# Final layer norm, last column block: reciprocal deviation kept in PSUM, and variance and mean work moved among the tensor, vector, scalar and Pool engines

A Trainium2 kernel in raw Bass, reviewed for correctness before it was run.

## The reference

~~~python
import math
import jax, jax.numpy as jnp
from jax import lax
import numpy as np
D_MODEL = 1024
BATCH = 1
SEQ = 1024
DEPTH = 1
DEC_BATCH = 8
DEC_SEQ = 1
PAST_LEN = 8192
PAGE_SIZE = 128
D_MIX = D_MODEL
D_HGRN = D_MIX // 2
D_S5 = D_MIX - D_HGRN
HGRN_HEAD_DIM = 128
HGRN_HEADS = D_HGRN // HGRN_HEAD_DIM
HGRN_CHUNK = 64
S5_GROUP_CH = 16
S5_GROUPS = D_S5 // S5_GROUP_CH
S5_STATE = 64
D_FF = ((8 * D_MODEL // 3 + 127) // 128) * 128
CONV_W = 3
D_IN_PROJ = 4 * D_HGRN + D_S5
ALPHA = (2 * DEPTH) ** 0.25
BETA = (8 * DEPTH) ** -0.25
LN_EPS = 1e-5
RMS_EPS = 1e-6
F_FLOOR = 1e-20
kernel_name = "hymba_hgrn2_s5_convffn_deepnorm_step"
def layer_norm(x, g, b):
    xf = x.astype(jnp.float32)
    mu = jnp.mean(xf, axis=-1, keepdims=True)
    xc = xf - mu
    var = jnp.mean(xc * xc, axis=-1, keepdims=True)
    return (xc * lax.rsqrt(var + LN_EPS) * g.astype(jnp.float32) + b.astype(jnp.float32)).astype(x.dtype)
def hgrn2_chunked(q, log_f, k, v, s0):
    B, T, H, DK = q.shape
    DV = v.shape[-1]
    c = min(HGRN_CHUNK, T)
    n = -(-T // c)
    pad = n * c - T
    def to_chunks(a):
        a = jnp.pad(a, ((0, 0), (0, pad), (0, 0), (0, 0)))
        return a.reshape(B, n, c, H, a.shape[-1]).transpose(1, 0, 2, 3, 4)
    causal = jnp.tril(jnp.ones((c, c), dtype=bool))[None, :, :, None, None]
    def step(S, inp):
        qc, lfc, kc, vc = inp
        b = jnp.cumsum(lfc, axis=1)
        diff = b[:, :, None] - b[:, None]
        decay = jnp.where(causal, jnp.exp(jnp.where(causal, diff, 0.0)), 0.0)
        scores = jnp.einsum('bthd,btshd,bshd->btsh', qc, decay, kc)
        o = (jnp.einsum('btsh,bshe->bthe', scores, vc)
             + jnp.einsum('bthd,bhde->bthe', qc * jnp.exp(b), S))
        b_last = b[:, -1]
        S_new = (jnp.exp(b_last)[..., None] * S
                 + jnp.einsum('bshd,bshe->bhde', kc * jnp.exp(b_last[:, None] - b), vc))
        return S_new, o
    S, o = lax.scan(step, s0, (to_chunks(q), to_chunks(log_f), to_chunks(k), to_chunks(v)))
    o = o.transpose(1, 0, 2, 3, 4).reshape(B, n * c, H, DV)[:, :T]
    return o, S
def hgrn2_mixer(q, fz, iv, g, lb, norm_g, s0):
    B, T, _ = q.shape
    f32 = jnp.float32
    fz32 = fz.astype(f32)
    lb32 = lb.astype(f32)
    f = lb32 + (1.0 - lb32) * jax.nn.sigmoid(fz32)
    log_f = jnp.log(jnp.maximum(f, F_FLOOR))
    k = (1.0 - lb32) * jax.nn.sigmoid(-fz32)
    heads = lambda a: a.reshape(B, T, HGRN_HEADS, HGRN_HEAD_DIM)
    o, s_new = hgrn2_chunked(heads(q.astype(f32)), heads(log_f), heads(k),
                             heads(iv.astype(f32)), s0.astype(f32))
    o = o * lax.rsqrt(jnp.mean(o * o, axis=-1, keepdims=True) + RMS_EPS) * norm_g.astype(f32)
    o = o.reshape(B, T, D_HGRN) * jax.nn.sigmoid(g.astype(f32))
    return o, s_new
def _complex_affine_combine(e1, e2):
    a1r, a1i, b1r, b1i = e1
    a2r, a2i, b2r, b2i = e2
    return (a2r * a1r - a2i * a1i,
            a2r * a1i + a2i * a1r,
            a2r * b1r - a2i * b1i + b2r,
            a2r * b1i + a2i * b1r + b2i)
def s5_mixer(u, lam_re, lam_im, log_dt, b_re, b_im, c_re, c_im, d_skip, w_glu, h_re0, h_im0):
    B, T, _ = u.shape
    f32 = jnp.float32
    u32 = u.astype(f32)
    ug = u32.reshape(B, T, S5_GROUPS, S5_GROUP_CH)
    lr = jnp.minimum(lam_re.astype(f32), -1e-4)
    li = lam_im.astype(f32)
    dt = jnp.exp(log_dt.astype(f32))[:, None]
    mag = jnp.exp(lr * dt)
    ab_re = mag * jnp.cos(li * dt)
    ab_im = mag * jnp.sin(li * dt)
    den = lr * lr + li * li
    nr = ab_re - 1.0
    coef_re = (nr * lr + ab_im * li) / den
    coef_im = (ab_im * lr - nr * li) / den
    br = b_re.astype(f32)
    bi = b_im.astype(f32)
    bb_re = coef_re[..., None] * br - coef_im[..., None] * bi
    bb_im = coef_re[..., None] * bi + coef_im[..., None] * br
    bu_re = jnp.einsum('btgj,gpj->tbgp', ug, bb_re)
    bu_im = jnp.einsum('btgj,gpj->tbgp', ug, bb_im)
    hr = h_re0.astype(f32)
    hi = h_im0.astype(f32)
    bu_re = bu_re.at[0].add(ab_re * hr - ab_im * hi)
    bu_im = bu_im.at[0].add(ab_re * hi + ab_im * hr)
    a_re = jnp.broadcast_to(ab_re, (T, 1, S5_GROUPS, S5_STATE))
    a_im = jnp.broadcast_to(ab_im, (T, 1, S5_GROUPS, S5_STATE))
    _, _, xr, xi = lax.associative_scan(_complex_affine_combine, (a_re, a_im, bu_re, bu_im), axis=0)
    y = (jnp.einsum('tbgp,gjp->btgj', xr, c_re.astype(f32))
         - jnp.einsum('tbgp,gjp->btgj', xi, c_im.astype(f32)))
    y = y.reshape(B, T, D_S5) + d_skip.astype(f32) * u32
    y = jax.nn.gelu(y, approximate=False)
    y = y * jax.nn.sigmoid(y @ w_glu.astype(f32))
    return y, xr[-1], xi[-1]
def conv_ffn(x, w_up, conv_w, conv_b, w_down, buf):
    T = x.shape[1]
    up = x @ w_up
    padded = jnp.concatenate([buf.astype(up.dtype), up], axis=1)
    h = conv_b + padded[:, 0:T] * conv_w[0]
    for j in range(1, CONV_W):
        h = h + padded[:, j:j + T] * conv_w[j]
    val, gate = jnp.split(h, 2, axis=-1)
    out = (jax.nn.silu(gate) * val) @ w_down
    return out, padded[:, -(CONV_W - 1):]
def trunk(x, s_hgrn, s_re, s_im, buf, params):
    (w_in, lb_logits, hgrn_norm_g, lam_re, lam_im, log_dt, b_re, b_im, c_re, c_im, d_skip,
     w_glu, w_out, ln1_g, ln1_b, w_up, conv_w, conv_b, w_down, ln2_g, ln2_b) = params
    sm = jax.nn.softmax(lb_logits.astype(jnp.float32), axis=0)
    lower_bounds = jnp.cumsum(sm, axis=0) - sm[0:1]
    new_h, new_re, new_im, new_buf = [], [], [], []
    for l in range(DEPTH):
        proj = x @ w_in[l]
        q, fz, iv, g, u = jnp.split(proj, [D_HGRN, 2 * D_HGRN, 3 * D_HGRN, 4 * D_HGRN], axis=-1)
        o_a, sa = hgrn2_mixer(q, fz, iv, g, lower_bounds[l], hgrn_norm_g[l], s_hgrn[l])
        o_b, sr, si = s5_mixer(u, lam_re[l], lam_im[l], log_dt[l], b_re[l], b_im[l],
                               c_re[l], c_im[l], d_skip[l], w_glu[l], s_re[l], s_im[l])
        mix = jnp.concatenate([o_a.astype(x.dtype), o_b.astype(x.dtype)], axis=-1) @ w_out[l]
        x = layer_norm(ALPHA * x + mix, ln1_g[l], ln1_b[l])
        ff, nb = conv_ffn(x, w_up[l], conv_w[l], conv_b[l], w_down[l], buf[l])
        x = layer_norm(ALPHA * x + ff, ln2_g[l], ln2_b[l])
        new_h.append(sa)
        new_re.append(sr)
        new_im.append(si)
        new_buf.append(nb)
    return x, jnp.stack(new_h), jnp.stack(new_re), jnp.stack(new_im), jnp.stack(new_buf)
def setup_inputs(seed: int = 0) -> dict:
    key = jax.random.key(seed)
    ks = jax.random.split(key, 32)
    f32 = jnp.float32
    nrm = lambda k, shape, s: jax.random.normal(k, shape, f32) * s
    lam_im_base = math.pi * jnp.arange(S5_STATE, dtype=f32)
    return {
        "x_prompt": nrm(ks[0], (BATCH, SEQ, D_MODEL), 1.0),
        "x_sample": nrm(ks[1], (DEC_BATCH, DEC_SEQ, D_MODEL), 1.0),
        "state_hgrn": nrm(ks[2], (DEPTH, DEC_BATCH, HGRN_HEADS, HGRN_HEAD_DIM, HGRN_HEAD_DIM), 0.5),
        "state_s5_re": nrm(ks[3], (DEPTH, DEC_BATCH, S5_GROUPS, S5_STATE), 0.5),
        "state_s5_im": nrm(ks[4], (DEPTH, DEC_BATCH, S5_GROUPS, S5_STATE), 0.5),
        "cache_ffn_conv": nrm(ks[5], (DEPTH, DEC_BATCH, CONV_W - 1, 2 * D_FF), 1.0),
        "w_in": nrm(ks[6], (DEPTH, D_MODEL, D_IN_PROJ), D_MODEL ** -0.5),
        "hgrn_lb_logits": nrm(ks[7], (DEPTH, D_HGRN), 0.1),
        "hgrn_norm_g": 1.0 + nrm(ks[8], (DEPTH, HGRN_HEAD_DIM), 0.02),
        "s5_lambda_re": -0.5 + nrm(ks[9], (DEPTH, S5_GROUPS, S5_STATE), 0.01),
        "s5_lambda_im": lam_im_base + nrm(ks[10], (DEPTH, S5_GROUPS, S5_STATE), 0.01),
        "s5_log_dt": jax.random.uniform(ks[11], (DEPTH, S5_GROUPS), f32,
                                        math.log(0.001), math.log(0.1)),
        "s5_b_re": nrm(ks[12], (DEPTH, S5_GROUPS, S5_STATE, S5_GROUP_CH), (2 * S5_GROUP_CH) ** -0.5),
        "s5_b_im": nrm(ks[13], (DEPTH, S5_GROUPS, S5_STATE, S5_GROUP_CH), (2 * S5_GROUP_CH) ** -0.5),
        "s5_c_re": nrm(ks[14], (DEPTH, S5_GROUPS, S5_GROUP_CH, S5_STATE), (2 * S5_STATE) ** -0.5),
        "s5_c_im": nrm(ks[15], (DEPTH, S5_GROUPS, S5_GROUP_CH, S5_STATE), (2 * S5_STATE) ** -0.5),
        "s5_d": nrm(ks[16], (DEPTH, D_S5), 1.0),
        "w_glu": nrm(ks[17], (DEPTH, D_S5, D_S5), D_S5 ** -0.5),
        "w_out": nrm(ks[18], (DEPTH, D_MIX, D_MODEL), BETA * D_MIX ** -0.5),
        "ln1_g": 1.0 + nrm(ks[19], (DEPTH, D_MODEL), 0.02),
        "ln1_b": nrm(ks[20], (DEPTH, D_MODEL), 0.01),
        "w_ffn_up": nrm(ks[21], (DEPTH, D_MODEL, 2 * D_FF), D_MODEL ** -0.5),
        "ffn_conv_w": nrm(ks[22], (DEPTH, CONV_W, 2 * D_FF), CONV_W ** -0.5),
        "ffn_conv_b": nrm(ks[23], (DEPTH, 2 * D_FF), 0.01),
        "w_ffn_down": nrm(ks[24], (DEPTH, D_FF, D_MODEL), BETA * D_FF ** -0.5),
        "ln2_g": 1.0 + nrm(ks[25], (DEPTH, D_MODEL), 0.02),
        "ln2_b": nrm(ks[26], (DEPTH, D_MODEL), 0.01),
    }
def reference(x_prompt, x_sample, state_hgrn, state_s5_re, state_s5_im, cache_ffn_conv,
              w_in, hgrn_lb_logits, hgrn_norm_g, s5_lambda_re, s5_lambda_im, s5_log_dt,
              s5_b_re, s5_b_im, s5_c_re, s5_c_im, s5_d, w_glu, w_out, ln1_g, ln1_b,
              w_ffn_up, ffn_conv_w, ffn_conv_b, w_ffn_down, ln2_g, ln2_b):
    params = (w_in, hgrn_lb_logits, hgrn_norm_g, s5_lambda_re, s5_lambda_im, s5_log_dt,
              s5_b_re, s5_b_im, s5_c_re, s5_c_im, s5_d, w_glu, w_out, ln1_g, ln1_b,
              w_ffn_up, ffn_conv_w, ffn_conv_b, w_ffn_down, ln2_g, ln2_b)
    bp = x_prompt.shape[0]
    f32 = jnp.float32
    zero_h = jnp.zeros((DEPTH, bp, HGRN_HEADS, HGRN_HEAD_DIM, HGRN_HEAD_DIM), f32)
    zero_s = jnp.zeros((DEPTH, bp, S5_GROUPS, S5_STATE), f32)
    zero_buf = jnp.zeros((DEPTH, bp, CONV_W - 1, 2 * D_FF), x_prompt.dtype)
    y_prompt, h_p, re_p, im_p, buf_p = trunk(x_prompt, zero_h, zero_s, zero_s, zero_buf, params)
    y_sample, h_s, re_s, im_s, buf_s = trunk(x_sample, state_hgrn, state_s5_re, state_s5_im,
                                             cache_ffn_conv, params)
    return (y_prompt, y_sample, h_p, re_p, im_p, buf_p, h_s, re_s, im_s, buf_s)
_drawn_inputs = setup_inputs
def setup_inputs(seed=0):
    import zlib
    import numpy as np
    out = dict(_drawn_inputs(seed))
    spreads = {}
    factors = {'hgrn_norm_g': 8.0,
     's5_lambda_re': 4.075,
     'ln1_g': 2.715,
     'ln1_b': 5.65,
     'ffn_conv_b': 8.0,
     'ln2_g': 2.804,
     'ln2_b': 5.605}
    for name, (base, spread) in spreads.items():
        noise = np.random.default_rng([zlib.crc32(name.encode()), seed]).standard_normal(out[name].shape)
        drawn = base * np.exp(spread * noise) if base else spread * noise
        out[name] = __import__('jax').numpy.asarray(drawn.astype(out[name].dtype))
    for name, factor in factors.items():
        out[name] = (out[name] * factor).astype(out[name].dtype)
    return out
~~~

## The kernel before

This version passed the check below.

Parts that the change does not touch are left out, as marked.

~~~python
import concourse.bass as bass
from concourse import mybir
from contextlib import ExitStack
F32 = mybir.dt.float32
F32R = mybir.dt.float32r
ALU = mybir.AluOpType
ACT = mybir.ActivationFunctionType
P = 128
D = 1024
KD = D // P
TP = 1024
NS = 8
T = TP + NS
NB = 3
CW = T // NB
HEADS = 4
CH = 128
NC = TP // CH
FF = 2816
JT = FF // P
G = 32
GC = G // HEADS
PR = GC // 2
SS = 64
L = 8
NL = TP // L
UC = NS + NL + NS
HC = NS + 1 + NL
ALPHA = 2.0 ** 0.25
LN_EPS = 1e-5
RMS_EPS = 1e-6
F_FLOOR = 1e-20
PARTS = [(0, 4), (4, 4), (8, 4), (12, 4), (16, 6)]
NK = max(n for _, n in PARTS[:-1])
QW = T // 4
# ... lines 36 to 38 left out
INV_TWO_PI = 0.15915494309189535
ROUND = 12582912.0
PI_SAFE = 3.1415925
U_N, F_N, GLU_N, OUT_N, FFN_N = 0, 4, 16, 20, 22
Y_GROUPS = [(0, 2, 4), (1, 3, 5), (6,), (7,)]
LEVELS = [1, 2, 4, 8, 16, 32, 64]
LAST = [(m, b) for m in range(2) for b in range(NB)] + [(m, b) for b in range(NB) for m in range(2, KD)]
HELD = 2 * NB
ACT_LEVEL = 6
HB = CH // 2
SB = CH // 4
LAST_BANKS = [3 * m + b for m, b in LAST[:HELD]]
SQ_SLOTS = 6
END = NB - 1
SHIFT_OF = 6
END_SQUARES = (6, 0, 1, 2, 3, 4, 5, 7)
END_POOL = (0, 1)
END_ACT = (2, 0, 3, 1, 4)
END_DVE = (5, 6, 7)
POOL_SCALED = (6, 7)
LOW_AFTER = 2
OUTS = [(m, b) for b in range(NB) for m in range(2, KD)]
AHEAD = [*range(HEADS, KD), *range(HEADS - 1)]
def unit_of(kind, h):
    return F_N + 3 * h + kind
DIRECT = (14, 15)
def rows_of(n):
    if n < GLU_N:
        return list(range(KD))
# ... lines 68 to 70 left out
PART = 1.32
Z_AFTER = {1: "z", 2: "zh", 3: "zl"}
LO_BEGIN, LO_END = 11, OUT_N + 2
LO_AFTER = 2
X_BUFS = 6
START = (3, 2)
WARM = 10
# ... lines 78 to 84 left out
SLOTS = [
# ... lines 86 to 90 left out
TAIL = "kt 1 kv 2 o save rload wh2 wl2 2 ms0 1 ms1 1 f30 m30 ms2 1 f31 l30 m31 f32 ahead p30 l31 m32 wh3 l32 p31 p32"
# ... lines 92 to 230 left out
ORDER = order()
# ... lines 232 to 249 left out
USES = bank_uses()
AHEAD_BANK = USES[("ms", HEADS - 1, 1)][0]
def out_bank(i):
    return i % 6 if i else 6 + AHEAD_BANK
KH = KD // 2
HW = KH * P
PLAIN = 2
COMBOS = ("A11", "S3", "S2", "S1", "A12", "S4", "A22")
PREPARED = COMBOS
SUMS = ("S3", "S2", "S1", "S4")
GROUPS = [("P10", "A11"), ("P11", "A11"), ("P70", "S3"), ("P60", "S2"), ("P61", "S2"), ("P71", "S3"), ("P50", "S1"),
          ("P51", "S1"), ("P20", "A12"), ("P21", "A12"), ("P30", "S4"), ("P31", "S4"), ("P40", "A22"), ("P41", "A22")]
PIECES = ("P10", "P11", "U20", "U21", "U40", "U41", "C120", "C121")
T_SUMS = ("T10", "T30", "T20", "T40", "T11", "T31", "T21", "T41")
T_PARTS = ("T30", "T20", "T21", "T31", "T10", "T11", "T40", "T41")
STAGE = (0, 1, 2, 3, 0, 1, 2, 3)
MIXES = ("C220", "C221", "C110", "C111", "C210", "C211")
# ... lines 267 to 271 left out
STAGES = stages()
# ... lines 273 to 279 left out
JOBS = [w for st in STAGES[1:] for w in weights_of(st)]
HI_COUNT = {w: i + 1 for i, w in enumerate(JOBS)}
LO_COUNT = {w: i + 1 for kinds in (("combo",), ("tile", "down", "last")) for i, w in enumerate(w for w in JOBS if w[0] in kinds)}
SUM_COUNT = {("combo", j, x): len(SUMS) * (j - PLAIN) + i + 1 for j in range(PLAIN, JT) for i, x in enumerate(SUMS)}
# ... lines 284 to 301 left out
LOAD = load_numbers()
# ... lines 303 to 319 left out
BEFORE = slot_users()
# ... lines 321 to 338 left out
def layer(nc, xT, w_units, w_v, w_glu, w_out, w_up, w_dn, s5q, s5p, dskip, lbl, normg, lnp, convp, s0, cache_old,
          yT, hp, s5st, cache_new, hs, cache_row0):
    ctx = ExitStack()
    with ctx:
        def sb(name, shape, dt=F32, c=ctx):
            return c.enter_context(nc.sbuf_tensor(name, shape, dt))
        def sem(name):
            return ctx.enter_context(nc.semaphore(name))
        XH, XL = sb("XH", [P, KD, T], F32R), sb("XL", [P, KD, T], F32R)
# ... lines 348 to 350 left out
        WS = [sb(f"WS{i}", [P, KD * P], F32, p0) for i in range(2)]
# ... lines 352 to 359 left out
        psum = ctx.enter_context(nc.psum_tensor("psum", [P, 8, 512], F32))
# ... lines 361 to 365 left out
        WVH, WVL = sb("WVH", [P, KD, 512], F32R, pa), sb("WVL", [P, KD, 512], F32R, pa)
        U = sb("U", [P, GC, UC], F32, pa)
        TM = sb("TM", [P, GC, P], F32, pa)
        BT = [sb(f"BT{i}", [P, PR, P], F32, pa) for i in range(2)]
        prm = [sb(f"prm{i}", [P, 320], F32, pa) for i in range(2)]
        lam = sb("lam", [P, 3, G // 2], F32, pa)
        CA = [sb(f"CA{i}", [P, PR, L + 1, 16], F32, pa) for i in range(2)]
        E = sb("E", [P, 2, PR, NL], F32, pa)
        PW = sb("PW", [P, 2, G // 2, L + 1], F32, pa)
# ... lines 375 to 377 left out
        XS = sb("XS", [P, KD, NS], F32, pa)
        KS = sb("KS", [P, 2, P], F32, pa)
# ... lines 380 to 389 left out
        WB = [H5[i][:, :, NS + 1:NS + 1 + NL] for i in range(2)]
# ... lines 391 to 400 left out
        FZ, Q, SG, QK, DP, SC = ([even[x], odd[x]] for x in ("FZ", "Q", "SG", "QK", "DP", "SC"))
        QP, K = [x[:, 0:TP] for x in QK], [x[:, TP:TP + T] for x in QK]
        KTQ = sb("KTQ", [P, T], F32, pb)
        KT = KTQ[:, 0:TP].rearrange("p (c n) -> p c n", c=NC)
        DG = sb("DG", [P, NC, SB], F32, pb)
        S_all = sb("S_all", [P, NC + 1, P], F32, pb)
        S0 = sb("S0", [P, NS, P], F32, pb)
        O = sb("O", [P, T], F32, pb)
        VB = sb("VB", [P, NS, P], F32, pb)
# ... lines 410 to 416 left out
        TR = sb("TR", [P, KD, T], F32R, p2)
        p2.close()
        R = sb("R", [P, KD, T])
        p2 = ExitStack()
        WOR = [sb(f"WOR{m}", [P, KD * P], F32, p2) for m in range(2, KD)]
        p2.close()
        p2 = ExitStack()
        WOL = [sb(f"WOL{m}", [P, KD * P], F32R, p2) for m in range(2, KD)]
        WOH = [sb(f"WOH{m}", [P, KD * P], F32R, p2) for m in range(2, KD)]
        p2.close()
        AH, AL = sb("AH", [P, NK, T], F32R), sb("AL", [P, NK, T], F32R)
        TH = sb("TH", [P, 4, KH, QW], F32R)
        RS = sb("RS", [P, T])
# ... lines 430 to 438 left out
        uscr = nc.dram_tensor("uscr", [HEADS, P, T], F32).ap()
        fscr = nc.dram_tensor("fscr", [3 * HEADS, P, T], F32).ap()
        yscr = nc.dram_tensor("yscr", [HEADS, P, GC * (NS + NL)], F32).ap()
        kscr = nc.dram_tensor("kscr", [HEADS, 32, PR, 2 * P], F32).ap()
        vscr = nc.dram_tensor("vscr", [NS, 512], F32).ap()
        oscr = nc.dram_tensor("oscr", [HEADS, P, T], F32).ap()
        rscr = nc.dram_tensor("rscr", [KD, P, T], F32).ap()
        def sems(names):
            return (sem(x) for x in names.split())
        def two(name):
# ... lines 449 to 467 left out
        sig_done, sg_done, kf_ready, qp_ready, lv_ready = sems("sig_done sg_done kf_ready qp_ready lv_ready")
        sf_ready, sq_ready, rms_e, o_full, o_out = sems("sf_ready sq_ready rms_e o_full o_out")
        vs_out, vb_in, sn_ready = sems("vs_out vb_in sn_ready")
        dg_used = sem("dg_used")
        ab_rows_in = [sem(f"ab_rows_in{i}") for i in range(HEADS)]
        g_hi, g_lo = sems("g_hi g_lo")
        z_ready, z_hi, z_lo, m_hi, m_lo = sems("z_ready z_hi z_lo m_hi m_lo")
        stage_in = [sem(f"stage_in{m}") for m in range(KD - 2)]
        wo_hi, wo_lo, out_done, out_evac = sems("wo_hi wo_lo out_done out_evac")
        acc1, mean1, xc1, sq1, sq1_low, sq_high = sems("acc1 mean1 xc1 sq1 sq1_low sq_high")
        sq1_all, sq2_all = sems("sq1_all sq2_all")
        var1, rstd1, t1, x1_hi, x1_lo, y_out = sems("var1 rstd1 t1 x1_hi x1_lo y_out")
        last_done, last_evac = sems("last_done last_evac")
        racc2, mean2, xc2, sq2, sq_used = sems("racc2 mean2 xc2 sq2 sq_used")
        var2, rstd2, t2, y_ready = sems("var2 rstd2 t2 y_ready")
        y_last = sem("y_last")
        rest_act, t2_pool = sems("rest_act t2_pool")
        cp_in, cache_out = two("cp_in"), two("cache_out")
        halo, u_full, h0_ready, conv_done, silu_done = sems("halo u_full h0_ready conv_done silu_done")
        a_ready, a_hi, a_lo = sems("a_ready a_hi a_lo")
        w_hi, c_lo, w_lo, w_sum = sems("w_hi c_lo w_lo w_sum")
        tile_done, group_done, down_done, piece, mix = sems("tile_done group_done down_done piece mix")
        h_full = two("h_full")
        rs_out = [sem(f"rs_out{i}") for i in range(4)]
        down_evac = sem("down_evac")
        r_saved = two("r_saved")
        t_sum, t_hi, t_lo = sems("t_sum t_hi t_lo")
        block = ctx.enter_context(nc.Block())
        def banks(slot):
# ... lines 497 to 520 left out
        def blk(b):
            return slice(CW * b, CW * b + CW)
        def evacuated_last(m, b):
            return last_evac, LAST.index((m, b)) + 1
        def square(n):
            if n >= KD * (NB - 1) + SQ_SLOTS:
                return hb[1][:, blk(n % KD - SQ_SLOTS)]
            return ub[n % SQ_SLOTS // NB][:, blk(n % NB)]
        end_mean = hb[0][:, blk(0)]
        end_square = hb[1][:, blk(END)]
        def half(buf, slot):
            return buf[slot // 2][:, HW * (slot % 2):HW * (slot % 2) + HW]
        def raw_half(x):
            i = int(x[2]) - 1
            return raw[int(x[1]) - 1][:, HW * i:HW * i + HW]
        def in_raw(n):
            return loaded[n % 2], 16 * (n // 2 + 1)
        def used(w):
            kind, j, x = w
            if kind == "combo":
# ... lines 541 to 544 left out
        def staged(m):
            return (RS[:, :], ub[0][:, 2:2 + T], ub[1][:, 2:2 + T], hb[1][:, :])[STAGE[m]]
        def staged_before(q, m):
            return 2 * q + m // 4
# ... lines 549 to 590 left out
        def _(sp):
# ... lines 592 to 832 left out
            for b in range(NB):
                for n, m in enumerate(range(KD) if b < END else END_ACT + END_DVE):
                    if b == END and m in END_DVE:
                        sp.wait_ge(y_last, END_DVE.index(m) + 1)
                    else:
                        sp.wait_ge(y_ready, KD * b + n + 1)
# ... lines 839 to 846 left out
        def _(act):
# ... lines 848 to 877 left out
            for step in ORDER:
# ... lines 879 to 957 left out
                elif kind == "level" and step[2] >= ACT_LEVEL:
                    l = step[2]
                    hh = LEVELS[l - 1]
                    ps, fr = use(step)
                    act.wait_ge(lv_ready, len(LEVELS) * c + l)
                    sc = SC[c % 2]
                    if l == ACT_LEVEL:
# ... lines 965 to 1029 left out
            def hi(w):
# ... lines 1031 to 1046 left out
                else:
                    act.wait_ge(*in_raw(LOAD[w]))
                    n = PARTS[j][1] * P
                    dst, src = wh[x % 4][:, 0:n], raw[x % 2][:, 0:n]
                act.activation(dst, src, ACT.Copy).then_inc(w_hi, 1)
            def layer_norm1():
                for m in range(4, KD):
# ... lines 1054 to 1079 left out
            def evacuate_tile(j, s):
# ... lines 1081 to 1089 left out
                act.wait_ge(cp_in[s], 16 * (j + 1))
                act.activation(b3(ub[s][:, 2:2 + T]), banks(s), ACT.Copy).then_inc(u_full, 1)
                act.activation(b3(hb[s][:, :]), banks(s), ACT.Identity, scale=cp[s][:, 2:3], bias=cp[s][:, 3:4]).then_inc(h_full[s], 1)
            def take(j, name, group, s, b, bank):
                act.wait_ge(group_done, group_count(j, group))
                act.wait_ge(conv_done, 2 * (j - 1) + s + 1)
                act.activation(ubq(s, b), psum[:, bank, 0:QW], ACT.Copy).then_inc(piece, 1)
            def tap(j, s):
                act.wait_ge(cp_in[s], 16 * (j + 1))
# ... lines 1099 to 1104 left out
                act.wait_ge(mix, mix_count(j, ("C111", "C211")[s]))
                act.activation(hb[s][:, :], ub[s][:, 2:2 + T], ACT.Identity, scale=cp[s][:, 2:3], bias=cp[s][:, 3:4]).then_inc(h_full[s], 1)
            def silu(j):
                act.wait_ge(conv_done, 2 * j + 2)
                act.activation(hb[1][:, :], hb[1][:, :], ACT.Silu).then_inc(silu_done, 1)
            def gated_hi(j):
                q = part_of(j)
                act.wait_ge(a_ready, j + 1)
                if q:
                    act.wait_ge(down_done, KD * q)
                act.activation(gated("H", j - PARTS[q][0]), a_row(j), ACT.Copy).then_inc(a_hi, 1)
            def high(x):
                act.wait_ge(t_sum, T_SUMS.index(x) + 1)
                if x[:2] in ("T1", "T4"):
                    act.wait_ge(tile_done, 2 * (PLAIN - 1))
                act.activation(t_high(x), t_sums(x), ACT.Copy).then_inc(t_hi, 1)
            for s in range(2):
                evacuate_tile(0, s)
            for (kind, j), before, nxt in zip(STAGES[1:], STAGES, STAGES[2:] + [None]):
# ... lines 1124 to 1206 left out
                else:
                    act.wait_ge(group_done, group_count(JT - 1, GROUPS[-1][0]))
                    gated_hi(held_row)
                    for m in range(2, KD):
# ... lines 1211 to 1214 left out
                        n = PARTS[j][1] * P
                        act.activation(XH[:, m, 0:n], raw[m % 2][:, 0:n], ACT.Copy).then_inc(w_hi, 1)
            exp_and_ln()
            for s in range(2):
                act.wait_ge(cache_out[s], 16 * JT)
            act.wait_ge(a_lo, JT)
            def squares(b):
                for i, m in enumerate(range(KD) if b < END else END_SQUARES):
                    if b == END and m >= SHIFT_OF:
                        act.wait_ge(*evacuated_last(m, b))
                    else:
                        act.wait_ge(xc2, KD * b + m + 1)
                    n = KD * b + i - SQ_SLOTS
                    if 0 <= n < KD * (NB - 1) and n % KD < 5:
                        act.wait_ge(sq_used, 4 * (n // KD) + max(n % KD, 1))
                    elif 0 <= n < KD * (NB - 1):
                        act.wait_ge(sq_high, 2 * (NB + n // KD) + max(n % KD - 5, 1))
                    me(act.activation(square(KD * b + i), R[:, m, blk(b)], ACT.Square), sq2)
            def inverse(b):
                act.wait_ge(var2, b + 1)
                me(act.activation(hb[0][:, blk(b)], psum[:, 7, 0:CW], ACT.Ln, bias=eps_ln[:, :]))
                me.sync()
                me(act.activation(hb[0][:, blk(b)], hb[0][:, blk(b)], ACT.Exp, scale=-0.5), rstd2)
            def affine(b, m):
                me(act.activation(R[:, m, blk(b)], R[:, m, blk(b)], ACT.Identity,
                                  scale=ln_sb[:, 2, m:m + 1], bias=ln_sb[:, 3, m:m + 1]), y_ready)
            squares(0)
            inverse(0)
            for m in range(KD):
                act.wait_ge(t2, m + 1)
                affine(0, m)
            squares(1)
            inverse(1)
            for m in range(KD - len(POOL_SCALED)):
                act.wait_ge(t2, KD + m + 1)
                affine(1, m)
            act.wait_ge(mean2, END)
            squares(END)
            act.wait_ge(mean2, NB + 1)
            me(act.activation(end_square, psum[:, 0, 0:CW], ACT.Square), rest_act)
            me(act.activation(end_mean, psum[:, 0, 0:CW], ACT.Copy), rest_act)
            inverse(END)
            for i, m in enumerate(POOL_SCALED):
                act.wait_ge(t2_pool, i + 1)
                affine(1, m)
            for m in END_ACT:
                if m in END_POOL:
                    act.wait_ge(t2_pool, len(POOL_SCALED) + END_POOL.index(m) + 1)
                else:
                    act.wait_ge(t2, 2 * KD - len(POOL_SCALED) + m - len(END_POOL) + 1)
                affine(END, m)
        @block.gpsimd
        def _(pool):
            me = Lane(pool, pool_own)
            def split_lo(n, slot, width):
                pool.wait_ge(hi_done, n + 1)
                me(pool.tensor_tensor(wl[slot][:, 0:width], raw[slot][:, 0:width], wh[slot][:, 0:width].bitcast(F32), ALU.subtract), lo_done)
            me(pool.memset(ident[:, :], 0.0))
            me.sync()
            me(pool.affine_select(out=ident[:, :], in_=ident[:, :], compare_op=ALU.not_equal, fill=1.0, base=0,
                                  pattern=[[-1, P]], channel_multiplier=1))
            me(pool.memset(U[:, :, :], 0.0))
# ... lines 1277 to 1306 left out
            def add_squares_x1(b, m):
# ... lines 1308 to 1310 left out
                a = sqacc[:, 0, :]
                pool.tensor_tensor(a, square(KD * b) if m == 1 else a, square(KD * b + m), ALU.add).then_inc(sq1_low, 1)
            for b in range(NB):
                acc = hb[1][:, blk(b)]
                top = KD - 1 if b < NB - 1 else KD - 2
                for m in range(1, top + 1):
# ... lines 1317 to 1324 left out
                    if b and m == 2:
                        for k in range(1, 5):
                            add_squares_x1(b - 1, k)
                        pool.wait_ge(sq1_low, 4 * b)
                        pool.wait_ge(sq_high, 2 * b)
                        pool.tensor_tensor(sqacc[:, 0, :], sqacc[:, 0, :], sqacc[:, 1, :], ALU.add).then_inc(sq1_all, 1)
            for k in range(1, 5):
                add_squares_x1(NB - 1, k)
# ... lines 1333 to 1349 left out
            def add_squares(b, m):
                pool.wait_ge(sq2, KD * b + m + 1)
                a = sqacc[:, 0, :]
                if m == 1 and b:
                    pool.wait_ge(var2, b)
                pool.tensor_tensor(a, square(KD * b) if m == 1 else a, square(KD * b + m), ALU.add).then_inc(sq_used, 1)
                pool.wait_ge(sq_used, 4 * b + m)
            for b in range(NB):
                acc = hb[1][:, blk(b)]
                top = (KD - 1, KD - 2, SHIFT_OF - 1)[b]
                for m in range(1, top + 1):
                    pool.wait_ge(*evacuated_last(m, b))
                    if m > 1:
                        me.sync(summed)
                    summed = me(pool.tensor_tensor(acc, R[:, 0, blk(b)] if m == 1 else acc, R[:, m, blk(b)], ALU.add),
                                racc2 if m == top else None)
                    if b and m == 3 - b:
                        for k in range(1, 5):
                            add_squares(b - 1, k)
                        pool.wait_ge(sq_high, 2 * (NB + b))
                        pool.tensor_tensor(sqacc[:, 0, :], sqacc[:, 0, :], sqacc[:, 1, :], ALU.add).then_inc(sq2_all, 1)
            pool.wait_ge(rstd2, END)
            for m in POOL_SCALED:
                pool.wait_ge(xc2, KD + m + 1)
                pool.tensor_tensor(R[:, m, blk(1)], R[:, m, blk(1)], hb[0][:, blk(1)], ALU.mult).then_inc(t2_pool, 1)
            pool.wait_ge(var2, END)
            a = sqacc[:, 0, :]
            for i in range(1, 4):
                pool.wait_ge(sq2, KD * END + i + 1)
                if i > 1:
                    me.sync(summed)
                summed = me(pool.tensor_tensor(a, square(KD * END) if i == 1 else a, square(KD * END + i), ALU.add),
                            sq2_all if i == 3 else None)
            pool.wait_ge(rest_act, 2)
            off = {}
            for m in END_POOL:
                pool.wait_ge(xc2, KD * END + m + 1)
                off[m] = me(pool.tensor_tensor(R[:, m, blk(END)], R[:, m, blk(END)], end_mean, ALU.subtract))
            pool.wait_ge(rstd2, NB)
            for m in END_POOL:
                me.sync(off[m])
                pool.tensor_tensor(R[:, m, blk(END)], R[:, m, blk(END)], hb[0][:, blk(END)], ALU.mult).then_inc(t2_pool, 1)
        @block.tensor
        def _(pe):
            def product(slot, k, xh, xl, b, first, last):
                w_h, w_l = wh[slot][:, k * P:(k + 1) * P], wl[slot][:, k * P:(k + 1) * P]
                for p_, (w, x) in enumerate(((w_h, xh), (w_h, xl), (w_l, xh))):
                    ins = nc.tensor.matmul(psum[:, 3 * slot + b, 0:CW], w, x[:, k, blk(b)],
                                           start=(first and p_ == 0), stop=(last and p_ == 2))
                return ins
            def products(slot, k, xh, xl, first, last, needs=((), (), ())):
                w_h, w_l = wh[slot][:, k * P:(k + 1) * P], wl[slot][:, k * P:(k + 1) * P]
                for p_, (w, x) in enumerate(((w_h, xh), (w_h, xl), (w_l, xh))):
                    for event in needs[p_]:
                        pe.wait_ge(*event)
# ... lines 1405 to 1430 left out
            for step in ORDER:
# ... lines 1432 to 1530 left out
                elif kind == "level":
# ... lines 1532 to 1536 left out
                    else:
                        pe.wait_ge(lv_ready, len(LEVELS) * c + l - 1)
                    u = Use(step)
                    q2 = lambda a: a.rearrange("p (b two x) -> p b two x", two=2, x=LEVELS[l - 1])[:, :, 1, :]
# ... lines 1541 to 1569 left out
                elif kind == "kt":
                    pe.wait_ge(lv_ready, len(LEVELS) * (c + 1))
                    for b in range(2):
                        u = Use((kind, c, b))
# ... lines 1574 to 1585 left out
                elif kind == "o":
                    pe.wait_ge(*freed(("level", c, len(LEVELS))))
                    for b in range(2):
                        pe.wait_ge(*freed(("kv", c, b)))
# ... lines 1590 to 1620 left out
            def mean_x1(b):
# ... lines 1622 to 1624 left out
                if b < NB - 1:
                    nc.tensor.matmul(psum[:, 6, 0:CW], ones_ln[:, :], hb[1][:, blk(b)], start=True, stop=True).then_inc(mean1, 1)
                    return
                nc.tensor.matmul(psum[:, 6, 0:CW], ones_ln[:, :], hb[1][:, blk(b)], start=True, stop=False)
                pe.wait_ge(out_evac, 6 * (b + 1))
                nc.tensor.matmul(psum[:, 6, 0:CW], ones_ln[:, :], R[:, KD - 1, blk(b)], start=False, stop=True).then_inc(mean1, 1)
            def variance_x1(b):
                if b < NB - 1:
                    pe.wait_ge(sq1_all, b + 1)
                    if b:
                        pe.wait_ge(rstd1, b)
                    nc.tensor.matmul(psum[:, 7, 0:CW], ones_ln[:, :], sqacc[:, 0, :], start=True, stop=True).then_inc(var1, 1)
                    return
                pe.wait_ge(sq1_low, 4 * (b + 1))
                pe.wait_ge(rstd1, b)
                nc.tensor.matmul(psum[:, 7, 0:CW], ones_ln[:, :], sqacc[:, 0, :], start=True, stop=False)
                pe.wait_ge(sq_high, 2 * (b + 1))
                nc.tensor.matmul(psum[:, 7, 0:CW], ones_ln[:, :], sqacc[:, 1, :], start=False, stop=True).then_inc(var1, 1)
            for bank in range(2):
                pe.wait_ge(free[bank], sum(1 for b, k in USES.values() if b == bank))
# ... lines 1645 to 1673 left out
            last.then_inc(mm_done, 1)
            def three(bank, w, k, xh, xl, start, stop, go_on=False):
                w_h, w_l = w
                for p_, (a, x) in enumerate(((w_h, xh), (w_h, xl), (w_l, xh))):
# ... lines 1678 to 1702 left out
            def up_pair(j, before):
                e = j - PLAIN
                for name, combo in GROUPS:
# ... lines 1706 to 1736 left out
                    if e == 0 and product_of in ("P4", "P5", "P6", "P7"):
                        x = {"P4": "T4", "P5": "T1", "P6": "T2", "P7": "T3"}[product_of] + name[2]
                        pe.wait_ge(t_lo, T_PARTS.index(x) + 1)
                    bank = {"P1": 6, "P6": 6, "P5": 6, "P3": 6, "P2": 0, "P7": 3, "P4": 3}[product_of] + p
                    i = slot(j, combo)
# ... lines 1742 to 1769 left out
            def group(i, ks):
# ... lines 1771 to 1778 left out
                if k == nk - 1:
                    last.then_inc(last_done, 1)
            def mean(b):
                pe.wait_ge(racc2, b + 1)
                if b:
                    pe.wait_ge(xc2, KD * b)
                if b == 0 or b == END:
                    nc.tensor.matmul(psum[:, 6, 0:CW], ones_ln[:, :], hb[1][:, blk(b)], start=True, stop=True).then_inc(mean2, 1)
                    return
                nc.tensor.matmul(psum[:, 6, 0:CW], ones_ln[:, :], hb[1][:, blk(b)], start=True, stop=False)
                pe.wait_ge(*evacuated_last(KD - 1, b))
                nc.tensor.matmul(psum[:, 6, 0:CW], ones_ln[:, :], R[:, KD - 1, blk(b)], start=False, stop=True).then_inc(mean2, 1)
            def variance(b):
                pe.wait_ge(sq2_all, b + 1)
                if b:
                    pe.wait_ge(rstd2, b)
                nc.tensor.matmul(psum[:, 7, 0:CW], ones_ln[:, :], sqacc[:, 0, :], start=True, stop=True).then_inc(var2, 1)
            for i in range(HELD):
                m, b = LAST[i]
                if b == 0:
                    pe.wait_ge(*low_done(("last", q, m)))
                if i == 0:
                    pe.wait_ge(a_lo, held_row)
                    pe.wait_ge(mix, mix_count(JT - 1, "C111"))
                if i == NB:
# ... lines 1804 to 1809 left out
            for i in range(HELD, len(LAST)):
# ... lines 1811 to 1814 left out
                if (m, b) in ((2, 2), (5, 2), (6, 2)):
# ... lines 1816 to 1821 left out
                    else:
                        mean(END)
                    group(i, range(cut, nk))
                else:
                    group(i, range(nk))
                if (m, b) == (3, 1):
                    mean(0)
                elif (m, b) == (6, 1):
                    variance(0)
            for m in range(SHIFT_OF, KD):
                pe.wait_ge(*evacuated_last(m, END))
                last = nc.tensor.matmul(psum[:, 0, 0:CW], ones_ln[:, :], R[:, m, blk(END)], start=(m == SHIFT_OF), stop=(m == KD - 1))
            last.then_inc(mean2, 1)
            pe.wait_ge(rstd2, END)
            pe.wait_ge(sq2_all, 3)
            nc.tensor.matmul(psum[:, 7, 0:CW], ones_ln[:, :], sqacc[:, 0, :], start=True, stop=False)
            pe.wait_ge(sq_high, 4 * NB + 2)
            nc.tensor.matmul(psum[:, 7, 0:CW], ones_ln[:, :], sqacc[:, 1, :], start=False, stop=True).then_inc(var2, 1)
        @block.vector
        def _(dve):
            me = Lane(dve, dve_own)
            TT, TS, STT = dve.tensor_tensor, dve.tensor_scalar, dve.scalar_tensor_tensor
            def use(name):
                b, k = USES[name]
                dve.wait_ge(fill[b], k + 1)
                return psum[:, 6 + b, :], (free[b], k + 1)
            me(dve.memset(ones_rms[:, :], 1.0 / P))
            me(dve.memset(ones_ln[:, :], 1.0 / D), dconsts)
            me(dve.memset(eps_rms[:, :], RMS_EPS))
            me(dve.memset(dk[:, :, :], 0.0))
# ... lines 1852 to 2206 left out
            def add_squares(b):
                a = sqacc[:, 1, :]
                for m in (6, 7):
                    dve.wait_ge(sq1, KD * b + m + 1)
                    if m > 6:
                        dve.wait_ge(sq_high, 2 * b + 1)
                    me(TT(a, square(KD * b + 5) if m == 6 else a, square(KD * b + m), ALU.add), sq_high)
            def scale_x1(b):
# ... lines 2215 to 2249 left out
            def low(x):
                dve.wait_ge(t_hi, T_PARTS.index(x) + 1)
                dve.tensor_tensor(t_low(x), t_sums(x), t_high(x).bitcast(F32), ALU.subtract).then_inc(t_lo, 1)
            def combine_rows(p, part):
# ... lines 2254 to 2293 left out
            def conv(j, s):
# ... lines 2295 to 2298 left out
                STT(h_[:, 0:TP], u_[:, 1:1 + TP], w[:, 1:2], h_[:, 0:TP], ALU.mult, ALU.add)
                STT(h_[:, TP:T], w[:, 12:20], w[:, 1:2], h_[:, TP:T], ALU.mult, ALU.add).then_inc(h0_ready, 1)
                dve.wait_ge(h0_ready, 2 * j + s + 1)
                STT(h_[:, 0:TP], u_[:, 0:TP], w[:, 0:1], h_[:, 0:TP], ALU.mult, ALU.add)
                STT(h_[:, TP:T], w[:, 4:12], w[:, 0:1], h_[:, TP:T], ALU.mult, ALU.add).then_inc(conv_done, 1)
            def gate(j):
                dve.wait_ge(silu_done, j + 1)
                if j == held_row:
                    dve.wait_ge(*stored_down(len(PARTS) - 2, 4))
                TT(a_row(j), hb[0][:, :], hb[1][:, :], ALU.mult).then_inc(a_ready, 1)
            def c11(j, p):
                dve.wait_ge(group_done, group_count(j, f"P2{p}"))
# ... lines 2311 to 2322 left out
            for (kind, j), before, nxt in zip(STAGES[1:], STAGES, STAGES[2:] + [None]):
# ... lines 2324 to 2387 left out
                elif kind == "down":
                    conv(before[1], 1)
                    for m in range(KD):
# ... lines 2391 to 2393 left out
                        if j == 0:
                            STT(r, r, ALPHA, banks(m % 2), ALU.mult, ALU.add).then_inc(down_evac, 1)
                        else:
                            TT(r, r, banks(m % 2), ALU.add).then_inc(down_evac, 1)
# ... lines 2398 to 2415 left out
            def center(b):
                dve.wait_ge(mean2, b + 1)
                for m in range(KD):
                    dve.wait_ge(*evacuated_last(m, b))
                    me(TT(R[:, m, blk(b)], R[:, m, blk(b)], psum[:, 6, 0:CW], ALU.subtract), xc2)
            def add_last_squares(b):
                a = sqacc[:, 1, :]
                if b:
                    dve.wait_ge(var2, b)
                for m in (6, 7):
                    dve.wait_ge(sq2, KD * b + m + 1)
                    if m > 6:
                        dve.wait_ge(sq_high, 2 * (NB + b) + 1)
                    TT(a, square(KD * b + 5) if m == 6 else a, square(KD * b + m), ALU.add).then_inc(sq_high, 1)
            def scale(b, ms=range(KD)):
                dve.wait_ge(rstd2, b + 1)
                for m in ms:
                    dve.wait_ge(xc2, KD * b + m + 1)
                    me(TT(R[:, m, blk(b)], R[:, m, blk(b)], hb[0][:, blk(b)], ALU.mult), t2)
            def shift(m, event=None):
                r = R[:, m, blk(END)]
                return me(STT(r, psum[:, 6, 0:CW], -KD / SHIFT_OF, r, ALU.mult, ALU.add), event)
            shifted = {}
            for i, (m, b) in enumerate(LAST):
                if (m, b) == (SHIFT_OF, END):
                    dve.wait_ge(mean2, NB)
                    for n in range(SHIFT_OF, KD):
                        dve.wait_ge(row_in[n], 64)
                        shifted[n] = shift(n)
                if (m, b) == (KD - 1, END):
                    for n in range(SHIFT_OF):
                        dve.wait_ge(*evacuated_last(n, END))
                        shift(n, xc2)
                if b == END and m >= SHIFT_OF:
                    me.sync(shifted[m])
                dve.wait_ge(last_done, i + 1)
                dve.wait_ge(row_in[m], 64)
                me(TT(R[:, m, blk(b)], R[:, m, blk(b)], psum[:, LAST_BANKS[i % HELD], 0:CW], ALU.add), last_evac)
                if (m, b) == (3, 1):
                    center(0)
                elif (m, b) == (5, 1):
                    add_last_squares(0)
                elif (m, b) == (6, 1):
                    scale(0, range(3))
                elif (m, b) == (7, 1):
                    scale(0, range(3, KD))
                    center(1)
                elif (m, b) == (3, 2):
                    add_last_squares(1)
                elif (m, b) == (5, 2):
                    scale(1, range(KD - len(POOL_SCALED)))
            a = sqacc[:, 1, :]
            base = 2 * (NB + END)
            dve.wait_ge(var2, END)
            for n in range(3):
                dve.wait_ge(sq2, KD * END + n + 6)
                if n:
                    dve.wait_ge(sq_high, base + n)
                TT(a, a if n else square(KD * END + 4), square(KD * END + n + 5), ALU.add).then_inc(sq_high, 1)
            dve.wait_ge(rest_act, 1)
            dve.wait_ge(sq_high, base + 3)
            STT(a, end_square, -float(KD), a, ALU.mult, ALU.add).then_inc(sq_high, 1)
            later = [m for m in range(KD) if m not in END_POOL]
            dve.wait_ge(rest_act, 2)
            off = {}
            for m in later:
                r = R[:, m, blk(END)]
                off[m] = me(TT(r, r, end_mean, ALU.subtract))
            dve.wait_ge(rstd2, NB)
            for m in later:
                me.sync(off[m])
                r = R[:, m, blk(END)]
                me(TT(r, r, hb[0][:, blk(END)], ALU.mult), t2)
            for m in END_DVE:
                dve.wait_ge(t2, 2 * KD - len(POOL_SCALED) + later.index(m) + 1)
                r = R[:, m, blk(END)]
                me(TS(r, r, ln_sb[:, 2, m:m + 1], ln_sb[:, 3, m:m + 1], ALU.mult, ALU.add), y_last)
_OUTS = [((KD, P, T), "yT"), ((HEADS, P, P), "hp"), ((HEADS, P, 2, PR, NS + 1), "s5st"),
         ((2 * JT, P, 2 + NS), "cache_new"), ((NS, HEADS, P, P), "hs"), ((NS, 2 * FF), "cache_row0")]
def _layout(x_prompt, x_sample, state_hgrn, state_s5_re, state_s5_im, cache_ffn_conv, w_in, hgrn_lb_logits, hgrn_norm_g,
            s5_lambda_re, s5_lambda_im, s5_log_dt, s5_b_re, s5_b_im, s5_c_re, s5_c_im, s5_d, w_glu, w_out, ln1_g, ln1_b,
            w_ffn_up, ffn_conv_w, ffn_conv_b, w_ffn_down, ln2_g, ln2_b):
    import numpy as np
    def tiles(w, kt, nt):
# ... lines 2500 to 2524 left out
def kernel(**inputs):
# ... lines 2526 to 2530 left out
    args = [nc.dram_tensor(f"in_{k}", a.shape, F32, kind="ExternalInput").ap() for k, a in arrays.items()]
    args += [nc.dram_tensor(f"out_{k}", shape, F32, kind="ExternalOutput").ap() for shape, k in _OUTS]
# ... lines 2533 to 2545 left out
~~~

## The change

The change shortens the tail of the second layer norm. The scalar engine now writes the reciprocal standard deviation into PSUM bank 7, and the vector engine scales rows straight from there. For the last block the tensor engine sums three of the eight squares and the mean-square correction itself, while Pool sums the other five. The vector engine takes the shifted mean directly from bank 0 and prepares the SBUF copy and the `-KD * mean^2` term. It also does the two late rows of block 1 that Pool used to scale.

~~~diff
--- before.py
+++ after.py
@@ -50,13 +50,14 @@
 LAST_BANKS = [3 * m + b for m, b in LAST[:HELD]]
 SQ_SLOTS = 6
 END = NB - 1
 SHIFT_OF = 6
-END_SQUARES = (6, 0, 1, 2, 3, 4, 5, 7)
+END_SQUARES = (6, 0, 1, 2, 3, 4, 7, 5)
+END_SUMMED = 5
 END_POOL = (0, 1)
 END_ACT = (2, 0, 3, 1, 4)
 END_DVE = (5, 6, 7)
-POOL_SCALED = (6, 7)
+LATE = (6, 7)
 LOW_AFTER = 2
 OUTS = [(m, b) for b in range(NB) for m in range(2, KD)]
 AHEAD = [*range(HEADS, KD), *range(HEADS - 1)]
 def unit_of(kind, h):
@@ -480,9 +481,9 @@
         last_done, last_evac = sems("last_done last_evac")
         racc2, mean2, xc2, sq2, sq_used = sems("racc2 mean2 xc2 sq2 sq_used")
         var2, rstd2, t2, y_ready = sems("var2 rstd2 t2 y_ready")
         y_last = sem("y_last")
-        rest_act, t2_pool = sems("rest_act t2_pool")
+        rest_done, t2_pool = sems("rest_done t2_pool")
         cp_in, cache_out = two("cp_in"), two("cache_out")
         halo, u_full, h0_ready, conv_done, silu_done = sems("halo u_full h0_ready conv_done silu_done")
         a_ready, a_hi, a_lo = sems("a_ready a_hi a_lo")
         w_hi, c_lo, w_lo, w_sum = sems("w_hi c_lo w_lo w_sum")
@@ -527,8 +528,9 @@
                 return hb[1][:, blk(n % KD - SQ_SLOTS)]
             return ub[n % SQ_SLOTS // NB][:, blk(n % NB)]
         end_mean = hb[0][:, blk(0)]
         end_square = hb[1][:, blk(END)]
+        rstd = psum[:, 7, 0:CW]
         def half(buf, slot):
             return buf[slot // 2][:, HW * (slot % 2):HW * (slot % 2) + HW]
         def raw_half(x):
             i = int(x[2]) - 1
@@ -1233,9 +1235,11 @@
             def inverse(b):
                 act.wait_ge(var2, b + 1)
                 me(act.activation(hb[0][:, blk(b)], psum[:, 7, 0:CW], ACT.Ln, bias=eps_ln[:, :]))
                 me.sync()
-                me(act.activation(hb[0][:, blk(b)], hb[0][:, blk(b)], ACT.Exp, scale=-0.5), rstd2)
+                me(act.activation(rstd, hb[0][:, blk(b)], ACT.Exp, scale=-0.5), rstd2)
+                if b == END:
+                    me(act.activation(hb[0][:, blk(b)], hb[0][:, blk(b)], ACT.Exp, scale=-0.5), rstd2)
             def affine(b, m):
                 me(act.activation(R[:, m, blk(b)], R[:, m, blk(b)], ACT.Identity,
                                   scale=ln_sb[:, 2, m:m + 1], bias=ln_sb[:, 3, m:m + 1]), y_ready)
             squares(0)
@@ -1244,25 +1248,20 @@
                 act.wait_ge(t2, m + 1)
                 affine(0, m)
             squares(1)
             inverse(1)
-            for m in range(KD - len(POOL_SCALED)):
+            for m in range(KD):
+                if m == LATE[0]:
+                    act.wait_ge(mean2, END)
+                    squares(END)
                 act.wait_ge(t2, KD + m + 1)
                 affine(1, m)
-            act.wait_ge(mean2, END)
-            squares(END)
-            act.wait_ge(mean2, NB + 1)
-            me(act.activation(end_square, psum[:, 0, 0:CW], ACT.Square), rest_act)
-            me(act.activation(end_mean, psum[:, 0, 0:CW], ACT.Copy), rest_act)
             inverse(END)
-            for i, m in enumerate(POOL_SCALED):
-                act.wait_ge(t2_pool, i + 1)
-                affine(1, m)
             for m in END_ACT:
                 if m in END_POOL:
-                    act.wait_ge(t2_pool, len(POOL_SCALED) + END_POOL.index(m) + 1)
+                    act.wait_ge(t2_pool, END_POOL.index(m) + 1)
                 else:
-                    act.wait_ge(t2, 2 * KD - len(POOL_SCALED) + m - len(END_POOL) + 1)
+                    act.wait_ge(t2, 2 * KD + m - len(END_POOL) + 1)
                 affine(END, m)
         @block.gpsimd
         def _(pool):
             me = Lane(pool, pool_own)
@@ -1367,26 +1366,22 @@
                         for k in range(1, 5):
                             add_squares(b - 1, k)
                         pool.wait_ge(sq_high, 2 * (NB + b))
                         pool.tensor_tensor(sqacc[:, 0, :], sqacc[:, 0, :], sqacc[:, 1, :], ALU.add).then_inc(sq2_all, 1)
-            pool.wait_ge(rstd2, END)
-            for m in POOL_SCALED:
-                pool.wait_ge(xc2, KD + m + 1)
-                pool.tensor_tensor(R[:, m, blk(1)], R[:, m, blk(1)], hb[0][:, blk(1)], ALU.mult).then_inc(t2_pool, 1)
             pool.wait_ge(var2, END)
             a = sqacc[:, 0, :]
-            for i in range(1, 4):
+            for i in range(1, END_SUMMED):
                 pool.wait_ge(sq2, KD * END + i + 1)
                 if i > 1:
                     me.sync(summed)
                 summed = me(pool.tensor_tensor(a, square(KD * END) if i == 1 else a, square(KD * END + i), ALU.add),
-                            sq2_all if i == 3 else None)
-            pool.wait_ge(rest_act, 2)
+                            sq2_all if i == END_SUMMED - 1 else None)
+            pool.wait_ge(rest_done, 1)
             off = {}
             for m in END_POOL:
                 pool.wait_ge(xc2, KD * END + m + 1)
                 off[m] = me(pool.tensor_tensor(R[:, m, blk(END)], R[:, m, blk(END)], end_mean, ALU.subtract))
-            pool.wait_ge(rstd2, NB)
+            pool.wait_ge(rstd2, NB + 1)
             for m in END_POOL:
                 me.sync(off[m])
                 pool.tensor_tensor(R[:, m, blk(END)], R[:, m, blk(END)], hb[0][:, blk(END)], ALU.mult).then_inc(t2_pool, 1)
         @block.tensor
@@ -1790,9 +1785,9 @@
                 nc.tensor.matmul(psum[:, 6, 0:CW], ones_ln[:, :], R[:, KD - 1, blk(b)], start=False, stop=True).then_inc(mean2, 1)
             def variance(b):
                 pe.wait_ge(sq2_all, b + 1)
                 if b:
-                    pe.wait_ge(rstd2, b)
+                    pe.wait_ge(t2, KD * b)
                 nc.tensor.matmul(psum[:, 7, 0:CW], ones_ln[:, :], sqacc[:, 0, :], start=True, stop=True).then_inc(var2, 1)
             for i in range(HELD):
                 m, b = LAST[i]
                 if b == 0:
@@ -1831,13 +1826,16 @@
             for m in range(SHIFT_OF, KD):
                 pe.wait_ge(*evacuated_last(m, END))
                 last = nc.tensor.matmul(psum[:, 0, 0:CW], ones_ln[:, :], R[:, m, blk(END)], start=(m == SHIFT_OF), stop=(m == KD - 1))
             last.then_inc(mean2, 1)
-            pe.wait_ge(rstd2, END)
-            pe.wait_ge(sq2_all, 3)
-            nc.tensor.matmul(psum[:, 7, 0:CW], ones_ln[:, :], sqacc[:, 0, :], start=True, stop=False)
-            pe.wait_ge(sq_high, 4 * NB + 2)
-            nc.tensor.matmul(psum[:, 7, 0:CW], ones_ln[:, :], sqacc[:, 1, :], start=False, stop=True).then_inc(var2, 1)
+            pe.wait_ge(t2, 2 * KD)
+            for n in range(END_SUMMED, KD):
+                pe.wait_ge(sq2, KD * END + n + 1)
+                nc.tensor.matmul(psum[:, 7, 0:CW], ones_ln[:, :], square(KD * END + n), start=(n == END_SUMMED), stop=False)
+            pe.wait_ge(rest_done, 2)
+            nc.tensor.matmul(psum[:, 7, 0:CW], ones_ln[:, :], end_square, start=False, stop=False)
+            pe.wait_ge(sq2_all, NB)
+            nc.tensor.matmul(psum[:, 7, 0:CW], ones_ln[:, :], sqacc[:, 0, :], start=False, stop=True).then_inc(var2, 1)
         @block.vector
         def _(dve):
             me = Lane(dve, dve_own)
             TT, TS, STT = dve.tensor_tensor, dve.tensor_scalar, dve.scalar_tensor_tensor
@@ -2430,9 +2428,9 @@
             def scale(b, ms=range(KD)):
                 dve.wait_ge(rstd2, b + 1)
                 for m in ms:
                     dve.wait_ge(xc2, KD * b + m + 1)
-                    me(TT(R[:, m, blk(b)], R[:, m, blk(b)], hb[0][:, blk(b)], ALU.mult), t2)
+                    me(TT(R[:, m, blk(b)], R[:, m, blk(b)], rstd, ALU.mult), t2)
             def shift(m, event=None):
                 r = R[:, m, blk(END)]
                 return me(STT(r, psum[:, 6, 0:CW], -KD / SHIFT_OF, r, ALU.mult, ALU.add), event)
             shifted = {}
@@ -2442,9 +2440,9 @@
                     for n in range(SHIFT_OF, KD):
                         dve.wait_ge(row_in[n], 64)
                         shifted[n] = shift(n)
                 if (m, b) == (KD - 1, END):
-                    for n in range(SHIFT_OF):
+                    for n in range(SHIFT_OF - 1):
                         dve.wait_ge(*evacuated_last(n, END))
                         shift(n, xc2)
                 if b == END and m >= SHIFT_OF:
                     me.sync(shifted[m])
@@ -2462,33 +2460,29 @@
                     center(1)
                 elif (m, b) == (3, 2):
                     add_last_squares(1)
                 elif (m, b) == (5, 2):
-                    scale(1, range(KD - len(POOL_SCALED)))
-            a = sqacc[:, 1, :]
-            base = 2 * (NB + END)
-            dve.wait_ge(var2, END)
-            for n in range(3):
-                dve.wait_ge(sq2, KD * END + n + 6)
-                if n:
-                    dve.wait_ge(sq_high, base + n)
-                TT(a, a if n else square(KD * END + 4), square(KD * END + n + 5), ALU.add).then_inc(sq_high, 1)
-            dve.wait_ge(rest_act, 1)
-            dve.wait_ge(sq_high, base + 3)
-            STT(a, end_square, -float(KD), a, ALU.mult, ALU.add).then_inc(sq_high, 1)
+                    scale(1, range(LATE[0]))
+            dve.wait_ge(*evacuated_last(SHIFT_OF - 1, END))
+            shift(SHIFT_OF - 1, xc2)
+            scale(1, LATE)
+            dve.wait_ge(mean2, NB + 1)
+            mean = psum[:, 0, 0:CW]
+            me(dve.tensor_copy(end_mean, mean), rest_done)
+            me.sync()
+            me(STT(end_square, mean, -float(KD), end_mean, ALU.mult, ALU.mult), rest_done)
             later = [m for m in range(KD) if m not in END_POOL]
-            dve.wait_ge(rest_act, 2)
             off = {}
             for m in later:
                 r = R[:, m, blk(END)]
-                off[m] = me(TT(r, r, end_mean, ALU.subtract))
+                off[m] = me(TT(r, r, mean, ALU.subtract))
             dve.wait_ge(rstd2, NB)
             for m in later:
                 me.sync(off[m])
                 r = R[:, m, blk(END)]
-                me(TT(r, r, hb[0][:, blk(END)], ALU.mult), t2)
+                me(TT(r, r, rstd, ALU.mult), t2)
             for m in END_DVE:
-                dve.wait_ge(t2, 2 * KD - len(POOL_SCALED) + later.index(m) + 1)
+                dve.wait_ge(t2, 2 * KD + later.index(m) + 1)
                 r = R[:, m, blk(END)]
                 me(TS(r, r, ln_sb[:, 2, m:m + 1], ln_sb[:, 3, m:m + 1], ALU.mult, ALU.add), y_last)
 _OUTS = [((KD, P, T), "yT"), ((HEADS, P, P), "hp"), ((HEADS, P, 2, PR, NS + 1), "s5st"),
          ((2 * JT, P, 2 + NS), "cache_new"), ((NS, HEADS, P, P), "hs"), ((NS, 2 * FF), "cache_row0")]
~~~

## The check

The check is the build for the chip, then a run in the instruction-level simulator with its race detector on. The run must end, and the outputs must be finite and agree with the reference within bounds. The ways it can end:

A. it passes
B. a data race: two accesses to the same memory (SBUF, PSUM or DRAM) that nothing orders, a PSUM bank conflict among them
C. a semaphore race: a wait that different increments can meet, or an increment or clear that is not ordered with a wait and can change what the wait sees
D. deadlock or hang: instructions wait on each other for ever, whether the build finds the cycle, the simulator stops, or the run times out
E. NaN or inf turns up in an output or on the way
F. wrong values: finite, but they differ from the reference by more than the check allows
G. a read of memory that was never written or still holds another tile's data, or an access out of bounds
H. the build refuses the kernel: no space, an operand or instruction that the hardware rules do not allow, or a check of the builder such as low-precision accumulation
I. the chip stops the program with an error

## The review, before the run

**PSUM bank 7.**
- `inverse(b)` reads the variance with Ln, syncs, then writes `rstd` over it.
- The vector engine reads it in `scale` after `rstd2 >= b + 1`.
- `variance(1)` overwrites it after `pe.wait_ge(t2, KD * b)`, which is 8, so all of block 0's scales are done.
- The END group starts after `t2 >= 16`. `scale(0)` gives 8, `scale(1, range(6))` gives 14 and `scale(1, LATE)` gives 16. Safe.
- At END the vector engine waits for `rstd2 >= 3` and Pool for 4. The extra Exp that serves Pool does not touch PSUM. Safe.

**END variance sum.**
- `END_SQUARES` is (6,0,1,2,3,4,7,5). Pool sums indices 0..4 and the tensor engine takes 5..7, each behind its own `sq2` count, so all eight rows are present.
- The correction is 128 · (−8 mean²) / 1024 = −mean². Correct.
- `sq2_all` reaches 3 = NB. The accumulation has one start and one stop. Safe.

**Counts.**
- `xc2` reaches 16 after two centers, 21 after five shifts, and 22 after `shift(SHIFT_OF - 1, xc2)`. The square of row 5 needs 22.
- The ACT waits on `t2` for block 1 are 9..16. For END they are 17, 18 and 19, and `END_DVE` uses 20..22.
- `t2_pool` reaches 2. `y_ready` keeps its order. All agree.

**Deadlock.** `squares(END)` precedes `affine(1, 6)`. It needs the evacuations and `shift(5)`, and neither waits for that affine. `scale(1, LATE)` needs only `rstd2 >= 2` from another engine. No cycle found.

**Scratch reuse.**
- `end_mean` overwrites `hb[0]` block 0. Its last reader, `inverse(0)`'s Exp, is ordered by `rstd2 >= 1`.
- `end_square` overwrites `hb[1]` block 2 after `mean2 >= 4`, so `mean(END)` has read it.
- Squares 22 and 23 use `hb[1]` blocks 0 and 1 after `mean2 >= 2`. Safe.

**R rows of block END: the least trusted place.**
- The scalar engine reads `R[:, m, blk(END)]` for every m in `squares(END)`. Afterwards the vector engine rewrites rows 2..7 in place with `off[m] = me(TT(r, r, mean, ALU.subtract))`.
- In the old code the vector engine first waited for `rest_act >= 2`. ACT raised that after all its squares in program order, so reads came before writes. The vector engine also waited on `sq2` for its own sums. Both waits are gone.
- The waits now standing before the subtraction are `evacuated_last(5, END)`, `rstd2 >= 2`, `xc2`, `mean2 >= NB + 1` and the engine's own `me.sync()`.
- `mean2 = 4` comes from the tensor engine after it waits only for evacuation of rows 6 and 7. Its `sq2` waits come after that increment. `rstd2 >= 2` concerns block 1.
- So no chain leads from ACT's Square of rows 2, 3, 4, 5 and 7 to the vector engine's write of the same bytes. The wait that would prove it, `rstd2 >= NB`, comes only after the subtraction.
- Row 5 shows it best. Its square is the last on ACT and is released by `shift(5)`. The vector engine can then run two scales, a copy, the `end_square` operation and three subtractions, and overwrite row 5. Only typical timing keeps ACT ahead.
- Pool's rows 0 and 1 are safe, because Pool has already waited for `sq2 >= 21`.

**Smaller doubt.** At END, two consecutive Exps have no sync between them. The first reads `hb[0]` block 2 and the second overwrites it.

**Same-engine read after write on row 5.** `me.sync()` after the copy covers `shift(5)`. Safe.

**Operands.** The ACT write to PSUM is fp32, and each vector instruction has at most one PSUM tensor input. Legal.

The missing order is a write-after-read hazard across engines, and a race detector should report it even if the values would come out right.

Chances: A 13%, B 79%, C 2%, D 2%, E 0.5%, F 2%, G 0.5%, H 1%, I 0%.

Forecast: B

## The result

The version failed with a data race.

~~~text
RaceCondition: Single-core race (core 0)
WRITE(R) without proper synchronization with prior op READ(R) which is Activation instruction #820, but this WRITE is only synchronized with Activation instructions through #810.
Prior Instruction I-3261 : ACT Activation wait:S[sq_high]>=9 out=[dt.float32@ub0_set+344:[[1034, 128], [1, 344]]] in=[dt.float32@R_set+2752:[[8256, 128], [1, 344]], 0, 1, 0] func=ActivationFunctionType.Square  update:S[sq2]++1
Current Instruction I-16401 : DVE TensorTensor out=[dt.float32@R_set+2752:[[8256, 128], [1, 344]]] in=[dt.float32@R_set+2752:[[8256, 128], [1, 344]], dt.float32@psum_set:[[4096, 128], [1, 344]]] op=AluOpType.subtract  update:S[dve_own]++1
~~~

## The repair

A later version passed the same check. Against the failing version:

~~~diff
--- before.py
+++ after.py
@@ -2467,18 +2467,19 @@
             scale(1, LATE)
             dve.wait_ge(mean2, NB + 1)
             mean = psum[:, 0, 0:CW]
             me(dve.tensor_copy(end_mean, mean), rest_done)
             me.sync()
             me(STT(end_square, mean, -float(KD), end_mean, ALU.mult, ALU.mult), rest_done)
             later = [m for m in range(KD) if m not in END_POOL]
             off = {}
             for m in later:
+                dve.wait_ge(sq2, KD * END + END_SQUARES.index(m) + 1)
                 r = R[:, m, blk(END)]
                 off[m] = me(TT(r, r, mean, ALU.subtract))
             dve.wait_ge(rstd2, NB)
             for m in later:
                 me.sync(off[m])
                 r = R[:, m, blk(END)]
                 me(TT(r, r, rstd, ALU.mult), t2)
             for m in END_DVE:
                 dve.wait_ge(t2, 2 * KD + later.index(m) + 1)
~~~

## Why

**The fault.** The message decodes exactly. `R` has 1032 columns per row, so `R_set+2752` is 2·1032 + 688: row 2, block `END`, which starts at column 688. The writer reads `psum_set` at offset 0, which is bank 0. It is therefore the vector engine's `off[m] = me(TT(r, r, mean, ALU.subtract))` at `m = 2`, the first entry of `later`.

The earlier reader is the scalar engine's Square of the same row. In `END_SQUARES` row 2 has index 3, so its output is `square(19)`. Since 19 % 6 = 1, that lies in `ub[0]`, block 1, which matches `ub0_set+344`. Its wait also matches: `n` = 16 + 3 − 6 = 13 and `n % KD` = 5, which gives 2·(3 + 1) + 1 = 9, the `sq_high` value printed.

**Why nothing orders the two.** The old vector code held the subtractions behind `dve.wait_ge(rest_act, 2)`. The scalar engine raised `rest_act` after `squares(END)` in its own program order, so every Square had read its row first.

The change computes `end_mean` and `end_square` on the vector engine, and both `rest_act` waits go. The tensor engine (three squares) and Pool (one) take over the vector engine's share of the END square sums, so its `sq2` waits for that block go too.

Before the subtractions there remain `rstd2 >= 2` (in `scale(1, LATE)`), `mean2 >= 4`, row evacuations and the engine's own syncs. The tensor engine raises the fourth `mean2` before it waits on any END square. `rstd2 >= 2` comes from `inverse(1)`.

Counting one number per activation back from #820, with waits not numbered, gives Squares of rows 1, 0 and 6 as #819 to #817, the six affines of block 1 as #816 to #811, and the Exp of `inverse(1)` as #810. That is the limit the tool names. The numbering rule is inferred, but the count fits.

The other subtractions add no wait on the scalar engine, so rows 3 to 7 lacked an order as well. The tool stopped at the first one; reports for the others were not run.

**The repair.** One line does it: `dve.wait_ge(sq2, KD * END + END_SQUARES.index(m) + 1)`, placed before each subtraction. Each Square raises `sq2` once, and 16 were raised in blocks 0 and 1. The waits for rows 2 to 7 are therefore 20, 21, 22, 24, 17 and 23. Each is the count at which that row's Square has completed.

This is a cure. It restores the missing write-after-read order and lets row 2 start before the last Square is done, which the old `rest_act` wait did not. It adds no cycle: the Square of row 5 needs `xc2 >= 22`, which `shift(SHIFT_OF - 1, xc2)` supplies earlier on the vector engine.

**What is not the cause.** The repair keeps the rest of the change: `rstd` in bank 7, the tensor engine's sum of three squares, the second Exp in `inverse(END)`, Pool's longer sum, and the late affines ahead of `inverse(END)`. With them in place the check passed.

**Not settled.** No value comparison of the failing version is shown, so it is unknown whether its numbers would have been wrong.

## On a chip

It could do harm on a chip: the Trainium skill's "Trainium Architecture — The Big Picture" says engines run in parallel and that unsynchronised access to the same memory is a real hazard. By the code, if the vector engine got there first, the Square would read a row with the remaining mean already removed while `end_square` still subtracted that mean's square, so the variance would come out wrong. Whether chip timing ever lets it win is not shown.

## The review in hindsight

The forecast was right, letter and cause. The deciding step was to list what still stands before the subtraction and ask whether any of it follows the Squares: "Its `sq2` waits come after that increment. `rstd2 >= 2` concerns block 1." That second point agrees with the tool's "only synchronized with Activation instructions through #810".

One small flaw: the review names "ACT's Square of rows 2, 3, 4, 5 and 7" and leaves out row 6. Row 6 is squared first, but its Square comes after `inverse(1)` and the first six affines of block 1 on the scalar engine, and no wait on the vector engine covers it. The repair's wait covers row 6 too, at count 17.

The review chose row 5 as the clearest example because its Square is last. The tool reported row 2 because it is the first entry of `later`. The doubt about the two unsynced Exps was harmless to this check: the repaired version keeps them and passed.

## What to carry to other kernels

When work moves from one engine to another, list every wait that goes with it and ask which other accesses that wait was ordering. Here a wait for a computed mean also kept in-place writes behind another engine's reads of the same rows. For each in-place update, find the semaphore that the last reader on each other engine raises on completion, and check that the writer waits for that count, or for something that follows it, before the write, since a wait placed after it proves nothing about that write.
